# Preparing the first down-projection weight operands during the last up-projection of the FFN

A Trainium2 kernel in Tile, reviewed for correctness before it was run.

## The reference

~~~python
import math
import jax, jax.numpy as jnp
from jax import lax
import numpy as np
D_MODEL = 2048
BATCH = 1
SEQ = 512
DEPTH = 1
DEC_BATCH = 1
DEC_SEQ = 64
PAST_LEN = 128
CHUNK = 64
N_META = 16
Q_BLOCK = 128
EPS = 1e-6
N_DIFF_HEADS = 8
DIFF_HEAD_DIM = 64
DIFF_V_DIM = 2 * DIFF_HEAD_DIM
D_DIFF_QK = N_DIFF_HEADS * 2 * DIFF_HEAD_DIM
D_DIFF = N_DIFF_HEADS * DIFF_V_DIM
DIFF_SCALE = DIFF_HEAD_DIM ** -0.5
N_MLA_HEADS = 8
MLA_NOPE_DIM = 128
MLA_ROPE_DIM = 64
MLA_V_DIM = 128
MLA_Q_LORA = 512
MLA_KV_LORA = 256
D_MLA = N_MLA_HEADS * MLA_V_DIM
MLA_SCALE = (MLA_NOPE_DIM + MLA_ROPE_DIM) ** -0.5
ROPE_THETA = 10000.0
D_MIX = D_DIFF + D_MLA
D_IN = 2 * D_DIFF_QK + D_DIFF + MLA_Q_LORA + MLA_KV_LORA + MLA_ROPE_DIM
OFF_K = D_DIFF_QK
OFF_V = 2 * D_DIFF_QK
OFF_CQ = OFF_V + D_DIFF
OFF_CKV = OFF_CQ + MLA_Q_LORA
OFF_KR = OFF_CKV + MLA_KV_LORA
REL_BUCKETS = 32
REL_MAX_DIST = 128
D_FF = ((8 * D_MODEL // 3 + 255) // 256) * 256
kernel_name = 'hymba_diff_mla_streaming_encoder_step'
def rmsnorm(x, g):
    xf = x.astype(jnp.float32)
    y = xf * lax.rsqrt(jnp.mean(xf * xf, axis=-1, keepdims=True) + EPS)
    return (y * g.astype(jnp.float32)).astype(x.dtype)
def rope(x, pos):
    half = x.shape[-1] // 2
    inv_freq = ROPE_THETA ** (-jnp.arange(half, dtype=jnp.float32) / half)
    ang = pos.astype(jnp.float32)[:, None] * inv_freq[None, :]
    shape = (1, pos.shape[0]) + (1,) * (x.ndim - 3) + (half,)
    cos = jnp.cos(ang).reshape(shape)
    sin = jnp.sin(ang).reshape(shape)
    xf = x.astype(jnp.float32)
    x1, x2 = xf[..., :half], xf[..., half:]
    return jnp.concatenate([x1 * cos - x2 * sin, x1 * sin + x2 * cos], axis=-1).astype(x.dtype)
def t5_bucket(rel):
    nb = REL_BUCKETS // 2
    max_exact = nb // 2
    ret = jnp.where(rel > 0, nb, 0)
    n = jnp.abs(rel)
    large = max_exact + (jnp.log(jnp.maximum(n, 1).astype(jnp.float32) / max_exact)
                         / math.log(REL_MAX_DIST / max_exact) * (nb - max_exact)).astype(jnp.int32)
    large = jnp.minimum(large, nb - 1)
    return ret + jnp.where(n < max_exact, n, large)
def project(h, pos, lp):
    B, L, _ = h.shape
    z = h @ lp['w_in']
    qd = z[..., :OFF_K].reshape(B, L, N_DIFF_HEADS, 2, DIFF_HEAD_DIM)
    kd = z[..., OFF_K:OFF_V].reshape(B, L, N_DIFF_HEADS, 2, DIFF_HEAD_DIM)
    vd = z[..., OFF_V:OFF_CQ].reshape(B, L, N_DIFF_HEADS, DIFF_V_DIM)
    cq = rmsnorm(z[..., OFF_CQ:OFF_CKV], lp['mla_q_norm_g'])
    qm = (cq @ lp['mla_w_uq']).reshape(B, L, N_MLA_HEADS, MLA_NOPE_DIM + MLA_ROPE_DIM)
    qm = jnp.concatenate([qm[..., :MLA_NOPE_DIM], rope(qm[..., MLA_NOPE_DIM:], pos)], axis=-1)
    ckv = rmsnorm(z[..., OFF_CKV:OFF_KR], lp['mla_kv_norm_g'])
    krope = rope(z[..., OFF_KR:], pos)
    return qd, kd, vd, qm, ckv, krope
def expand_latent(ckv, w_ukv):
    B, K, _ = ckv.shape
    kv = (ckv @ w_ukv).reshape(B, K, N_MLA_HEADS, MLA_NOPE_DIM + MLA_V_DIM)
    return kv[..., :MLA_NOPE_DIM], kv[..., MLA_NOPE_DIM:]
def attend_block(qd, qm, qpos, qchunk, kd, vd, km, krope, vm, kpos, kchunk, rel_bias, lam):
    neg = jnp.finfo(jnp.float32).min
    visible = kchunk[None, :] <= qchunk[:, None]
    bias = jnp.moveaxis(rel_bias[t5_bucket(kpos[None, :] - qpos[:, None])], -1, 0).astype(jnp.float32)
    s = jnp.einsum('bqhcd,bkhcd->bhcqk', qd, kd).astype(jnp.float32) * DIFF_SCALE + bias[None, :, None]
    p = jax.nn.softmax(jnp.where(visible, s, neg), axis=-1)
    p = p[:, :, 0] - lam * p[:, :, 1]
    o_d = jnp.einsum('bhqk,bkhe->bqhe', p.astype(vd.dtype), vd)
    qn, qr = qm[..., :MLA_NOPE_DIM], qm[..., MLA_NOPE_DIM:]
    sm = (jnp.einsum('bqhd,bkhd->bhqk', qn, km)
          + jnp.einsum('bqhr,bkr->bhqk', qr, krope)).astype(jnp.float32) * MLA_SCALE
    pm = jax.nn.softmax(jnp.where(visible, sm, neg), axis=-1)
    o_m = jnp.einsum('bhqk,bkhe->bqhe', pm.astype(vm.dtype), vm)
    return o_d, o_m
def blocked_attention(qd, qm, qpos, qchunk, kd, vd, km, krope, vm, kpos, kchunk, rel_bias, lam):
    L = qd.shape[1]
    nb = -(-L // Q_BLOCK)
    pad = nb * Q_BLOCK - L
    def to_blocks(a):
        a = jnp.pad(a, [(0, 0), (0, pad)] + [(0, 0)] * (a.ndim - 2))
        a = a.reshape((a.shape[0], nb, Q_BLOCK) + a.shape[2:])
        return jnp.moveaxis(a, 1, 0)
    def from_blocks(a):
        a = jnp.moveaxis(a, 0, 1)
        return a.reshape((a.shape[0], nb * Q_BLOCK) + a.shape[3:])[:, :L]
    qpos_b = jnp.pad(qpos, (0, pad), mode='edge').reshape(nb, Q_BLOCK)
    qchunk_b = jnp.pad(qchunk, (0, pad), mode='edge').reshape(nb, Q_BLOCK)
    def one_block(blk):
        bqd, bqm, bpos, bchunk = blk
        return attend_block(bqd, bqm, bpos, bchunk, kd, vd, km, krope, vm, kpos, kchunk, rel_bias, lam)
    o_d, o_m = lax.map(one_block, (to_blocks(qd), to_blocks(qm), qpos_b, qchunk_b))
    return from_blocks(o_d), from_blocks(o_m)
def trunk_layer(x, pos, chunk, past, lp, rel_bias, lam_init):
    B, L, _ = x.shape
    h = rmsnorm(x, lp['norm_attn_g'])
    qd, kd, vd, qm, ckv, krope = project(h, pos, lp)
    lamp = lp['diff_lambda'].astype(jnp.float32)
    lam = (jnp.exp(jnp.sum(lamp[0] * lamp[1])) - jnp.exp(jnp.sum(lamp[2] * lamp[3])) + lam_init)
    if past is None:
        km, vm = expand_latent(ckv, lp['mla_w_ukv'])
        o_d, o_m = blocked_attention(qd, qm, pos, chunk, kd, vd, km, krope, vm, pos, chunk, rel_bias, lam)
    else:
        pk, pv, pckv, pkr = past
        P = pk.shape[1]
        kd_all = jnp.concatenate([pk.astype(kd.dtype), kd], axis=1)
        vd_all = jnp.concatenate([pv.astype(vd.dtype), vd], axis=1)
        ckv_all = jnp.concatenate([pckv.astype(ckv.dtype), ckv], axis=1)
        kr_all = jnp.concatenate([pkr.astype(krope.dtype), krope], axis=1)
        past_pos = jnp.arange(P, dtype=jnp.int32)
        kpos = jnp.concatenate([past_pos, pos])
        kchunk = jnp.concatenate([past_pos // CHUNK, chunk])
        km, vm = expand_latent(ckv_all, lp['mla_w_ukv'])
        o_d, o_m = attend_block(qd, qm, pos, chunk, kd_all, vd_all, km, kr_all, vm, kpos, kchunk, rel_bias, lam)
    o_d = rmsnorm(o_d, lp['diff_subln_g']) * (1.0 - lam_init)
    mix = jnp.concatenate([o_d.reshape(B, L, D_DIFF), o_m.reshape(B, L, D_MLA)], axis=-1)
    x = x + mix @ lp['w_out']
    h = rmsnorm(x, lp['norm_ffn_g'])
    x = x + (jax.nn.silu(h @ lp['ffn_w_gate']) * (h @ lp['ffn_w_up'])) @ lp['ffn_w_down']
    return x, (kd, vd, ckv, krope)
def setup_inputs(seed: int = 0) -> dict:
    key = jax.random.key(seed)
    ks = jax.random.split(key, 24)
    f32 = jnp.float32
    def nrm(k, shape, scale):
        return jax.random.normal(k, shape, f32) * scale
    def gain(k, shape):
        return 1.0 + 0.02 * jax.random.normal(k, shape, f32)
    return {
        'x_prompt': nrm(ks[0], (BATCH, SEQ, D_MODEL), 1.0),
        'x_sample': nrm(ks[1], (DEC_BATCH, DEC_SEQ, D_MODEL), 1.0),
        'cache_diff_k': nrm(ks[2], (DEPTH, DEC_BATCH, PAST_LEN, N_DIFF_HEADS, 2, DIFF_HEAD_DIM), 1.0),
        'cache_diff_v': nrm(ks[3], (DEPTH, DEC_BATCH, PAST_LEN, N_DIFF_HEADS, DIFF_V_DIM), 1.0),
        'cache_mla_ckv': nrm(ks[4], (DEPTH, DEC_BATCH, PAST_LEN, MLA_KV_LORA), 1.0),
        'cache_mla_krope': nrm(ks[5], (DEPTH, DEC_BATCH, PAST_LEN, MLA_ROPE_DIM), 1.0),
        'meta_tokens': nrm(ks[6], (N_META, D_MODEL), 1.0),
        'rel_bias': nrm(ks[7], (REL_BUCKETS, N_DIFF_HEADS), 0.5),
        'norm_attn_g': gain(ks[8], (DEPTH, D_MODEL)),
        'w_in': nrm(ks[9], (DEPTH, D_MODEL, D_IN), D_MODEL ** -0.5),
        'diff_lambda': nrm(ks[10], (DEPTH, 4, DIFF_HEAD_DIM), 0.1),
        'diff_subln_g': gain(ks[11], (DEPTH, DIFF_V_DIM)),
        'mla_q_norm_g': gain(ks[12], (DEPTH, MLA_Q_LORA)),
        'mla_w_uq': nrm(ks[13], (DEPTH, MLA_Q_LORA, N_MLA_HEADS * (MLA_NOPE_DIM + MLA_ROPE_DIM)), MLA_Q_LORA ** -0.5),
        'mla_kv_norm_g': gain(ks[14], (DEPTH, MLA_KV_LORA)),
        'mla_w_ukv': nrm(ks[15], (DEPTH, MLA_KV_LORA, N_MLA_HEADS * (MLA_NOPE_DIM + MLA_V_DIM)), MLA_KV_LORA ** -0.5),
        'w_out': nrm(ks[16], (DEPTH, D_MIX, D_MODEL), D_MIX ** -0.5),
        'norm_ffn_g': gain(ks[17], (DEPTH, D_MODEL)),
        'ffn_w_gate': nrm(ks[18], (DEPTH, D_MODEL, D_FF), D_MODEL ** -0.5),
        'ffn_w_up': nrm(ks[19], (DEPTH, D_MODEL, D_FF), D_MODEL ** -0.5),
        'ffn_w_down': nrm(ks[20], (DEPTH, D_FF, D_MODEL), D_FF ** -0.5),
        'final_norm_g': gain(ks[21], (D_MODEL,)),
    }
def reference(x_prompt, x_sample, cache_diff_k, cache_diff_v, cache_mla_ckv, cache_mla_krope,
              meta_tokens, rel_bias, norm_attn_g, w_in, diff_lambda, diff_subln_g,
              mla_q_norm_g, mla_w_uq, mla_kv_norm_g, mla_w_ukv, w_out, norm_ffn_g,
              ffn_w_gate, ffn_w_up, ffn_w_down, final_norm_g):
    B, S, _ = x_prompt.shape
    L = N_META + S
    meta = jnp.broadcast_to(meta_tokens[None].astype(x_prompt.dtype), (B, N_META, D_MODEL))
    xp = jnp.concatenate([meta, x_prompt], axis=1)
    pos_p = jnp.arange(L, dtype=jnp.int32)
    chunk_p = jnp.where(pos_p < N_META, -1, (pos_p - N_META) // CHUNK)
    P = cache_diff_k.shape[2]
    Ds = x_sample.shape[1]
    pos_s = P + jnp.arange(Ds, dtype=jnp.int32)
    chunk_s = pos_s // CHUNK
    xs = x_sample
    rows_p = []
    rows_s = []
    for l in range(DEPTH):
        lp = {
            'norm_attn_g': norm_attn_g[l], 'w_in': w_in[l], 'diff_lambda': diff_lambda[l],
            'diff_subln_g': diff_subln_g[l], 'mla_q_norm_g': mla_q_norm_g[l], 'mla_w_uq': mla_w_uq[l],
            'mla_kv_norm_g': mla_kv_norm_g[l], 'mla_w_ukv': mla_w_ukv[l], 'w_out': w_out[l],
            'norm_ffn_g': norm_ffn_g[l], 'ffn_w_gate': ffn_w_gate[l], 'ffn_w_up': ffn_w_up[l],
            'ffn_w_down': ffn_w_down[l],
        }
        lam_init = 0.8 - 0.6 * math.exp(-0.3 * l)
        xp, rp = trunk_layer(xp, pos_p, chunk_p, None, lp, rel_bias, lam_init)
        past = (cache_diff_k[l], cache_diff_v[l], cache_mla_ckv[l], cache_mla_krope[l])
        xs, rs = trunk_layer(xs, pos_s, chunk_s, past, lp, rel_bias, lam_init)
        rows_p.append(rp)
        rows_s.append(rs)
    y_prompt = rmsnorm(xp[:, N_META:], final_norm_g)
    y_sample = rmsnorm(xs, final_norm_g)
    new_diff_k_prompt = jnp.stack([r[0] for r in rows_p])
    new_diff_v_prompt = jnp.stack([r[1] for r in rows_p])
    new_mla_ckv_prompt = jnp.stack([r[2] for r in rows_p])
    new_mla_krope_prompt = jnp.stack([r[3] for r in rows_p])
    new_diff_k_sample = jnp.stack([r[0] for r in rows_s])
    new_diff_v_sample = jnp.stack([r[1] for r in rows_s])
    new_mla_ckv_sample = jnp.stack([r[2] for r in rows_s])
    new_mla_krope_sample = jnp.stack([r[3] for r in rows_s])
    return (y_prompt, y_sample, new_diff_k_prompt, new_diff_v_prompt, new_mla_ckv_prompt,
            new_mla_krope_prompt, new_diff_k_sample, new_diff_v_sample, new_mla_ckv_sample,
            new_mla_krope_sample)
_drawn_inputs = setup_inputs
def setup_inputs(seed=0):
    import zlib
    import numpy as np
    out = dict(_drawn_inputs(seed))
    spreads = {}
    factors = {'norm_attn_g': 2.822,
     'diff_subln_g': 4.785,
     'mla_q_norm_g': 8.0,
     'mla_kv_norm_g': 2.926,
     'norm_ffn_g': 4.273,
     'final_norm_g': 7.618,
     'cache_diff_k': 8.0,
     'cache_diff_v': 8.0,
     'cache_mla_ckv': 8.0,
     'cache_mla_krope': 8.0}
    for name, (base, spread) in spreads.items():
        noise = np.random.default_rng([zlib.crc32(name.encode()), seed]).standard_normal(out[name].shape)
        drawn = base * np.exp(spread * noise) if base else spread * noise
        out[name] = __import__('jax').numpy.asarray(drawn.astype(out[name].dtype))
    for name, factor in factors.items():
        out[name] = (out[name] * factor).astype(out[name].dtype)
    return out
~~~

## The kernel before

This version passed the check below.

Parts that the change does not touch are left out, as marked.

~~~python
import math
from contextlib import ExitStack
import numpy as np
import concourse.bass as bass
import concourse.tile as tile
from concourse import mybir
from concourse._compat import with_exitstack
F32 = mybir.dt.float32
F32R = mybir.dt.float32r
AF = mybir.ActivationFunctionType
ALU = mybir.AluOpType
AX = mybir.AxisListType
PSUM = bass.MemoryType.PSUM
DRAM = bass.MemoryType.DRAM
P = 128
D = 2048
KC = D // P
SEQ, NM, NS, PAST = 512, 16, 64, 128
OWN = NS + NM
T = OWN + SEQ
TH = T // 2
TP = T + PAST
TQ = NS + SEQ
QH = TQ // 2
KEPT = ((0, NS, 0), (OWN, SEQ, NS))
TPH = TP // 2
H = 8
DH = 64
QL, KVL = 512, 256
FF = 5632
FC = FF // P
EPS = 1e-6
LAM_INIT = 0.8 - 0.6 * math.exp(-0.3 * 0)
MLA_SCALE = (128 + 64) ** -0.5
BIG = 2.0**100
NREL = 656
OFF_K, OFF_V, OFF_CQ, OFF_CKV, OFF_KR = 1024, 2048, 3072, 3584, 3840
WR_BUFS, WH_BUFS, Z_BUFS, OT_BUFS = 2, 2, 3, 4
class Streams:
    def __init__(self):
        self.now = 0.0
        self.live = []
        self.slots = {}
    def bank(self, name, bufs):
        self.slots[name] = [0.0] * bufs
    def take(self, name):
        free = self.slots[name]
        while not free or free[0] > self.now:
            yield max(free[0] - self.now, 0.01) if free else 0.1
        free.pop(0)
    def give(self, name, delay):
        self.slots[name].append(self.now + delay)
        self.slots[name].sort()
    def spawn(self, rank, gen, after=()):
        e = dict(rank=rank, gen=gen, ready=self.now, after=list(after), done=False)
# ... lines 56 to 93 left out
):
    nc = tc.nc
    V, S, G = nc.vector, nc.scalar, nc.gpsimd
    st = Streams()
    PE = OrderedTensorEngine(tc, st)
    cp = ctx.enter_context(tc.tile_pool(name="cp", bufs=1, reuse_waits="tile"))
    dp = ctx.enter_context(tc.tile_pool(name="dp", bufs=1, space=DRAM))
    wp_cm = tc.tile_pool(name="wp", bufs=2, side="right", reuse_waits="tile")
# ... lines 102 to 107 left out
    def const(name, shape, src):
        t = cp.tile(shape, F32, name=name)
# ... lines 110 to 114 left out
    def sub_lo(lo, src, hi):
        V.tensor_tensor(lo, src, f32(hi), op=ALU.subtract)
    def split(hi, lo, src):
        S.activation(hi, src, AF.Copy)
        sub_lo(lo, src, hi)
# ... lines 120 to 128 left out
    def weights(src, kcs, cols, dup=False, pool=None):
        pool = pool or wp
        wr = pool.tile([P, kcs, cols], F32, name="wr", tag="wr", bufs=WR_BUFS)
# ... lines 132 to 137 left out
        wh = pool.tile([P, kcs, cols], F32R, name="wh", tag="wh", bufs=WH_BUFS)
        wl = pool.tile([P, kcs, cols], F32R, name="wl", tag="wl", bufs=WH_BUFS)
        split(wh, wl, wr)
        return wh, wl
    def mm3(outs, wh, wl, xh, xl, start, stop):
        n = len(outs)
        for p, (w, x) in enumerate(((wh, xh), (wh, xl), (wl, xh))):
            for i in range(n):
                PE.matmul(outs[i], w, x[i], start=start and p == 0, stop=stop and p == 2)
    def halves(ap):
        n = ap.shape[1] // 2
# ... lines 149 to 166 left out
    def probabilities_times_values(pt_b, p5, pm, vm, vkeys, vown, vpast, pool, tbank, pso, pace, done, bufs, transposed):
        def evac(name, src, rows, cols):
            hi = pool.tile([P, cols], F32R, name=name + "h", tag="pkh", bufs=bufs)
            lo = pool.tile([P, cols], F32R, name=name + "l", tag="pkl", bufs=bufs)
            split(hi[0:rows], lo[0:rows], src[0:rows, 0:cols])
            return hi, lo
        def times_values(n, p, c0):
            (vh, vl), (ph, pl) = vkeys[n], p
            for m, (a, b) in enumerate(((vh, ph), (vh, pl), (vl, ph))):
                PE.matmul(po[:, c0:512], a, b, start=False, stop=(n == 3 and m == 2))
        yield from st.take("po")
        po = pso.tile([P, 512], F32, name="po", tag="po")
# ... lines 179 to 216 left out
        p5h = pool.tile([P, 2, NS], F32R, name="p5h")
        p5l = pool.tile([P, 2, NS], F32R, name="p5l")
        split(p5h, p5l, tp[:, 0:2 * P].rearrange("p (a b) -> p a b", a=2)[:, :, 0:NS])
        transposed["done"] = True
        for a in last:
# ... lines 222 to 227 left out
        po5 = pso.tile([P, 512], F32, name="po", tag="po")
# ... lines 229 to 238 left out
    xspill = dp.tile([KC, P, TQ], F32, name="xspill")
    x1spill = dp.tile([KC, P, TQ], F32, name="x1spill")
    x2spill = dp.tile([KC, P, TQ], F32, name="x2spill")
    opspill = dp.tile([FC // 2, P, 8, 2, QH], F32, name="opspill")
    mspill = dp.tile([KC, P, TQ], F32, name="mspill")
    trow = dp.tile([H, NREL], F32, name="trow")
    tsk = dp.tile([H, P, NREL], F32, name="tsk")
    def skewed(h, first, rows, cols):
        return bass.AP(tsk.tensor, tsk.offset + h * P * NREL + first, [[NREL - 1, rows], [1, cols]])
    with ExitStack() as ph:
        xp_cm = tc.tile_pool(name="xp", bufs=1, side="right", reuse_waits="tile")
        xp = xp_cm.__enter__()
        az = ph.enter_context(tc.tile_pool(name="az", bufs=1, reuse_waits="tile"))
        pj = ph.enter_context(tc.tile_pool(name="pj", bufs=2, space=PSUM, reuse_waits="tile"))
        pss = ExitStack()
        wide = pss.enter_context(tc.tile_pool(name="pss", bufs=2, space=PSUM, reuse_waits="tile"))
        second = {}
        def pjt():
            return pj.tile([P, 2, 512], F32, name="ps", tag="ps")
        def sbig(name="sp"):
            return wide.tile([P, 2, 512], F32, name=name, tag="sp")
        def sbank(name="sp"):
            return second["bank"].tile([P, 512], F32, name=name, tag="sp")
        def tbank(name="tp"):
            return pst.tile([P, 512], F32, name=name, tag="tp")
        def ztile(name="z"):
            return az.tile([P, T], F32, name=name, tag="z", bufs=Z_BUFS)
        xh = [xp.tile([P, T], F32R, name=f"xh{k}") for k in range(KC)]
        xl = [xp.tile([P, T], F32R, name=f"xl{k}") for k in range(KC)]
        xs1 = list(zip(xh, xl))
        rb = az.tile([P, T], F32, name="rb", tag="rb")
        lamv = az.tile([P, 2], F32, name="lamv")
        ones_r = cp.tile([P, P], F32R, name="ones")
# ... lines 272 to 275 left out
        with tc.tile_pool(name="xn", bufs=1, reuse_waits="tile") as xn:
            first_gain = xn.tile([KC, P], F32, name="first_gain")
            S.dma_start(first_gain, g_attn.rearrange("(c p) -> c p", p=P))
            ssp = az.tile([P, 6, 4], F32, name="ssp")
            V.memset(ssp, 1.0)
            junk = xn.tile([P, 512], F32, name="junk")
            xt_in = {}
            def load_x(cg):
                cs = slice(cg * 512, (cg + 1) * 512)
                for j in (0, 1, 2, 3, 5):
                    o, n = tok[j]
                    t = xn.tile([P, 1 + (j == 3), 512], F32, name="xn", tag=f"xn{j}", bufs=3)
                    second_queue = S.dma_start if cg == 0 and j in (1, 2, 5) else load
                    if j == 0:
                        load(t[0:NS, 0], x_sample[:, cs])
# ... lines 291 to 315 left out
            def load_both(c, start):
                raw[c] = wp.tile([P, 8, P], F32, name="wr", tag="wr", bufs=WR_BUFS)
# ... lines 318 to 320 left out
            def split_both(c):
                wh = wp.tile([P, 8, P], F32R, name="wh", tag="wh", bufs=WH_BUFS)
                wl = wp.tile([P, 8, P], F32R, name="wl", tag="wl", bufs=WH_BUFS)
                split(wh, wl, raw[c])
                both[c] = wh, wl
            def project_both(kc):
# ... lines 327 to 344 left out
            lamt = xn.tile([P, 4, DH], F32, name="lamt")
# ... lines 346 to 349 left out
            gA = cp.tile([P, KC], F32, name="gA")
# ... lines 351 to 358 left out
            ss = az.tile([P, 6], F32, name="ss")
            rc = az.tile([P, 6], F32, name="rc")
# ... lines 361 to 363 left out
            lprod = xn.tile([P, 2, DH], F32, name="lprod")
            lsum = xn.tile([P, 2], F32, name="lsum")
# ... lines 366 to 373 left out
        pst = ph.enter_context(tc.tile_pool(name="pst", bufs=1, space=PSUM, reuse_waits="tile"))
        pso = ph.enter_context(tc.tile_pool(name="pso", bufs=1, space=PSUM, reuse_waits="tile"))
        psv = pss.enter_context(tc.tile_pool(name="psv", bufs=1, space=PSUM, reuse_waits="tile"))
        zl = ph.enter_context(tc.tile_pool(name="zl", bufs=1, reuse_waits="tile"))
        zx = ph.enter_context(tc.tile_pool(name="zx", bufs=1, reuse_waits="tile"))
        ap_cm = tc.tile_pool(name="ap", bufs=1, reuse_waits="tile")
        ap = ap_cm.__enter__()
        qs = [[[ap.tile([P, T], F32R, name=f"q{i}{c}{s}") for s in "hl"] for c in range(2)] for i in range(2)]
        pt_b = [ap.tile([P, NM + P * (b + 1)], F32, name=f"p{b}") for b in range(4)]
        pmt = ap.tile([80, 512], F32R, name="pm")
        vmt = [ap.tile([80, P], F32R, name=f"vm{i}") for i in range(2)]
        for t in [pmt] + vmt:
            G.memset(f32(t), 0.0)
        p5 = ap.tile([P, 2 * P], F32, name="p5")
        G.memset(p5, 0.0)
        def natural(src32, dst_p, dst_s, keep):
# ... lines 390 to 393 left out
            na = ap.tile([P, 4, P], F32, name="na", tag="na")
# ... lines 395 to 401 left out
            nb = ap.tile([OWN, P], F32, name="nb", tag="nb")
# ... lines 403 to 407 left out
        def keys(h, z, kk):
            c = slice(h * P, (h + 1) * P)
            ck = ap.tile([P, P], F32, name="ck", tag="ck", bufs=2)
# ... lines 411 to 431 left out
        def values(h, z, vh, vl):
            c = slice(h * P, (h + 1) * P)
            cv = ap.tile([P, P], F32, name="cv", tag="ck", bufs=2)
            load(cv, cache_v[:, c])
            split(vh[:, 5, :], vl[:, 5, :], cv)
            yield 1.2
            def keep(na, nb):
                split(vh[:, 1:5, :], vl[:, 1:5, :], na)
                stack_own(vh[:, 0, :], nb[0:NS])
                meta_values(vmt[h % 2], nb[NS:OWN])
# ... lines 442 to 444 left out
        gT = cp.tile([P, rows], F32, name="gT")
# ... lines 446 to 448 left out
        def diff_attend(h, kk, vh, vl):
            if h + 2 < H:
                skew(h + 2)
            bias = ap.tile([P, 528], F32, name="bias")
            load(bias, skewed(h, 127, P, 528))
            G.memset(bias[0:64, 464:528], -BIG)
            bias5 = ap.tile([NS, P + NS], F32, name="bias5")
            load(bias5, skewed(h, 399, NS, P + NS))
            yield 3.0
            for b in range(5):
                ls = ap.tile([P, 2], F32, name="ls", tag="ls", bufs=4)
# ... lines 460 to 463 left out
                for c in range(2):
                    nm = ap.tile([P, 2], F32, name="nm", tag="nm", bufs=4)
                    e = ap.tile([P, 528], F32, name="e", tag="e", bufs=3)
# ... lines 467 to 492 left out
            o32 = zx.tile([P, TQ], F32, name="o32", tag="o32")
# ... lines 494 to 498 left out
            sq = ap.tile([P, TQ], F32, name="sq")
            r = ap.tile([P, TQ], F32, name="r")
            S.activation(sq, o32, AF.Square)
            sqh = ap.tile([P, TQ], F32R, name="sqh", tag="pkh", bufs=2)
            sql = ap.tile([P, TQ], F32R, name="sql", tag="pkl", bufs=2)
            split(sqh, sql, sq)
            yield 4.5
            for i in range(2):
# ... lines 507 to 524 left out
        qsum = zx.tile([P, T], F32, name="qsum", tag="qsum")
        keyed, turned, projected = (dict(done=False) for _ in range(3))
        def projections():
# ... lines 528 to 535 left out
            def new_keys(h, ps):
# ... lines 537 to 539 left out
                kk[h % 2] = [ap.tile([P, TP], F32R, name=f"kk{c}", bufs=2) for c in range(2)]
                stack_keys(kk[h % 2], slice(PAST, TP), z)
                nat[2 * h] = st.spawn(0, keys(h, z, kk[h % 2]))
            def bias_table():
                oh = [zl.tile([32, NREL // 2], F32, name=f"oh{i}", tag=f"zl{i}") for i in range(2)]
                trs = [zl.tile([H, NREL // 2], F32, name=f"trs{i}", tag=f"zl{2 + i}") for i in range(2)]
                rbt = zl.tile([32, H], F32, name="rbt", tag="zl4")
                gains = zl.tile([P, P], F32, name="gains", tag="zl5")
# ... lines 548 to 559 left out
                banks = [tbank("ptr"), pso.tile([P, 512], F32, name="ptr", tag="po")]
# ... lines 561 to 573 left out
            def first_rows():
# ... lines 575 to 577 left out
                banks = [tbank("prb"), pso.tile([P, 512], F32, name="prb", tag="po")]
# ... lines 579 to 593 left out
            for h in range(H):
# ... lines 595 to 605 left out
                else:
                    ps = psv.tile([P, 2, 512], F32, name="ps")
# ... lines 608 to 616 left out
                else:
                    pss.close()
                    second["bank"] = pss.enter_context(tc.tile_pool(name="psb", bufs=2, space=PSUM, reuse_waits="tile"))
                vh = ap.tile([P, 6, P], F32R, name="vh", bufs=2)
                vl = ap.tile([P, 6, P], F32R, name="vl", bufs=2)
# ... lines 622 to 625 left out
            for i in (4, 5, 6, 0, 1, 2, 3):
# ... lines 627 to 635 left out
                zs[i] = (zx if i == 6 else zl).tile([P, T], F32, name=f"zl{i}", tag=f"zl{i}")
# ... lines 637 to 663 left out
        def second_part():
            yield [keyed]
            ap_cm.__exit__(None, None, None)
            mx = second["mx"] = ph.enter_context(tc.tile_pool(name="mx", bufs=1, reuse_waits="tile"))
            for name, shape, src in (("rot", [P, P], c_rot), ("cos", [P, T], c_cos), ("sin", [P, T], c_sin)):
                second[name] = mx.tile(shape, F32, name=name)
                G.dma_start(second[name], src)
            cn = mx.tile([P, 2, P], F32, name="cn")
            load(cn, cache_ckv.rearrange("p (a c) -> p a c", a=2))
            rn = mx.tile([P, 2, 64], F32, name="rn")
            for i in range(2):
                load(rn[:, i, :], cache_kr)
            second["rk"] = [mx.tile([P, TP], F32R, name=f"rk{s}") for s in "hl"]
            second["c"] = [mx.tile([P, 2, TP], F32R, name=f"c{s}") for s in "hl"]
            second["kr"] = mx.tile([P, T], F32, name="kr")
            mo = ph.enter_context(tc.tile_pool(name="mo", bufs=1, reuse_waits="tile"))
            mixh.extend(mo.tile([P, TQ], F32R, name=f"mxh{h}") for h in range(H))
            mixl.extend(mo.tile([P, TQ], F32R, name=f"mxl{h}") for h in range(H))
# ... lines 682 to 691 left out
            aq.append(ph.enter_context(tc.tile_pool(name="aq", bufs=1, side="right", reuse_waits="tile")))
# ... lines 693 to 696 left out
            shared["pm"] = aq[0].tile([80, 512], F32R, name="pm")
            shared["vm"] = aq[0].tile([80, 2 * P], F32R, name="vm")
            shared["p5"] = [aq[0].tile([P, 2 * P], F32, name=f"p5{i}") for i in range(2)]
# ... lines 700 to 716 left out
        def latents(cn, rn):
            mx = second["mx"]
            (rkh, rkl), (ch, cl), kr = (second[n] for n in ("rk", "c", "kr"))
            for i in range(2):
                split(ch[:, i, PAST:TP], cl[:, i, PAST:TP], zs[4 + i])
            yield 9.0
            yield from rope(kr, zs[6])
# ... lines 724 to 727 left out
            for i in range(2):
                PE.transpose(pk[:, (1 + i) * P:(2 + i) * P], cn[:, i, :], ident)
            split(rkh[:, 0:P], rkl[:, 0:P], pk[:, 0:P])
            split(ch[:, :, 0:P], cl[:, :, 0:P], pk[:, P:3 * P].rearrange("p (a b) -> p a b", a=2))
            st.give("tp", 3.0)
            split(rkh[:, PAST:TP], rkl[:, PAST:TP], kr)
            yield 3.0
            for j in range(5):
# ... lines 736 to 741 left out
                nn = mx.tile([P, 320], F32, name="nn", bufs=2)
# ... lines 743 to 755 left out
        def query_latents():
            cqh = [aq[0].tile([P, T], F32R, name=f"cqh{i}") for i in range(4)]
            cql = [aq[0].tile([P, T], F32R, name=f"cql{i}") for i in range(4)]
# ... lines 759 to 763 left out
            second["rsq"] = rsq = az.tile([P, T], F32, name="rsq", tag="rb")
# ... lines 765 to 775 left out
        def mix_out():
            for i in range(KC):
# ... lines 778 to 785 left out
                x = zx.tile([P, T], F32, name="xo", tag="zl6" if i % 2 else "qsum")[:, 0:TQ]
# ... lines 787 to 815 left out
        def feed():
# ... lines 817 to 819 left out
            wr = second["mx"].tile(shape, F32, name="mr", tag="mr", bufs=2)
            for k in range(shape[1]):
                load(wr[:, k], src[:, k])
            wh = second["mx"].tile(shape, F32R, name="mh", tag="mh", bufs=2)
            wl = second["mx"].tile(shape, F32R, name="ml", tag="ml", bufs=2)
            split(wh, wl, wr)
            ready.append((wh, wl))
        def rotary_queries(j):
# ... lines 828 to 835 left out
            for i in range(2):
                if j % 2:
                    rq.append(aq[0].tile([P, T], F32R, name=f"rq{i}"))
                else:
                    rq.append(zl.tile([P, T], F32R, name=f"rq{i}", tag=f"zl{4 + i}"))
# ... lines 841 to 844 left out
        def pair_values(j):
            wh, wl = ready.pop(0)
            ch, cl = second["c"]
            vh = aq[0].tile([P, 6, 2 * P], F32R, name="vh")
            vl = aq[0].tile([P, 6, 2 * P], F32R, name="vl")
            for i, (o, n) in enumerate([(PAST, OWN)] + [(PAST + OWN + P * t, P) for t in range(4)] + [(0, P)]):
# ... lines 851 to 858 left out
                else:
                    split(vh[0:n, i, :], vl[0:n, i, :], pv[0:n, 0:256])
                st.give("tp", 2.0 if i else 2.6)
                yield 0.5
            feed()
            valued[j].update(done=True, v=(vh, vl))
        def queries_keys(h):
            z = yield from q_project(*ready.pop(0), "zn")
            feed()
            qnh = zl.tile([P, T], F32R, name="qnh", tag=f"zl{h % 2}")
            qnl = zl.tile([P, T], F32R, name="qnl", tag=f"zl{2 + h % 2}")
            split(qnh, qnl, z)
            yield 0.5
            wh, wl = ready.pop(0)
# ... lines 873 to 881 left out
            kmh = aq[0].tile([P, TP], F32R, name="kmh", bufs=2)
            kml = aq[0].tile([P, TP], F32R, name="kml", bufs=2)
            kv3 = lambda t: t.rearrange("p (a b) -> p a b", a=2)
            split(kv3(kmh), kv3(kml), ps[:, :, 0:TPH])
            st.give("ps", 2.5)
            return (qnh, qnl), (kmh, kml)
        def latent_attend(h, qn, km):
            i = h % 2
            pb = [aq[0].tile([P, NM + P * (b + 1)], F32, name=f"p{b}", bufs=2) for b in range(4)]
            p5 = shared["p5"][i]
            yield 2.0
            for b in range(5):
# ... lines 894 to 898 left out
                nm = aq[0].tile([P, 2], F32, name="nm", tag="nm", bufs=4)
                ls = aq[0].tile([P, 2], F32, name="ls", tag="ls", bufs=4)
                e = aq[0].tile([P, 528], F32, name="e", tag="e", bufs=2)
                sps = []
                for m, (l, r) in enumerate(cuts):
                    yield from st.take("sp")
                    sp = sbank()
                    for a, (q, k) in enumerate(((qh, kh), (qh, kl), (ql, kh), (rq[i], rkh), (rq[i], rkl))):
                        PE.matmul(sp[0:n, 0:r - l], q[:, q0:q0 + n], k[:, k0 + l:k0 + r], start=a == 0, stop=a == 4)
                    if b < 4 and r == W:
                        V.memset(sp[0:64, r - l - 64:r - l], -BIG)
                    V.tensor_reduce(nm[0:n, m:m + 1], sp[0:n, 0:r - l], axis=AX.X, op=ALU.max, negate=True)
# ... lines 911 to 930 left out
            o32 = zx.tile([P, TQ], F32, name="o32", tag="o32")
# ... lines 932 to 959 left out
    PE = nc.tensor
    wp_cm.__exit__(None, None, None)
    def pool(name, side="left"):
        cm = tc.tile_pool(name=name, bufs=1, side=side, reuse_waits="tile")
# ... lines 964 to 966 left out
    rb2 = rw.tile([P, TQ], F32, name="rb2")
    sq2 = rw.tile([P, TQ], F32, name="sq2")
    operands = {}
    ORDER = (1, 2, 4, 5, 6, 3, 7)
    CHAIN = ((1, "a"), (5, "b"), (6, "a"), (2, "c"), (7, "a"), (3, "b"), (4, "a"))
    WIDE = ((1, "a"), (2, "c"), (4, "d"), (5, "b"), (6, "a"), (3, "b"), (7, "a"))
    def operand(m, p, src):
        hl = bc.tile([P, 2, QH], F32R, name=f"b{p}_{m}")
# ... lines 975 to 980 left out
    def token_operands(pool, m, b1, b2):
        b11, b12, b21, b22 = quarters(b1, b2)
        def sum_tile():
            return pool.tile([P, QH], F32, name="bs", tag="bs", bufs=2)
# ... lines 985 to 989 left out
        G.tensor_tensor(t, b12, b11, op=ALU.subtract)
        operand(m, 5, t)
        yield
        G.tensor_tensor(t, b22, t, op=ALU.subtract)
        operand(m, 6, t)
        yield
        G.tensor_tensor(t, b21, t, op=ALU.subtract)
        operand(m, 4, t)
        yield
        operand(m, 3, b22)
        yield
        t = sum_tile()
        G.tensor_tensor(t, b22, b12, op=ALU.subtract)
        operand(m, 7, t)
        yield
    def load_raw(pool, src, r0, nk, c0, bufs, tag="raw", start=load):
        r = pool.tile([P, nk, 256], F32, name="raw", tag=tag, bufs=bufs)
        start(r, src[r0:r0 + nk * P, c0:c0 + 256].rearrange("(k p) c -> p k c", p=P))
        return r
    pm = ctx.enter_context(tc.tile_pool(name="pm", bufs=8, space=PSUM, reuse_waits="tile"))
    def pmt():
        return pm.tile([P, 512], F32, name="m", tag="m")
    def winograd(wpool, spool, raws, slots, take, banks=None, engine=V, step=lambda: None, stag=("ws", 3),
                 chain=()):
        first, last = not banks, take is not None
        banks = {} if banks is None else banks
        def split_weights(n, srcs):
            wh = wpool.tile([P, n, P], F32R, name="wh", tag="wh", bufs=2)
            wl = wpool.tile([P, n, P], F32R, name="wl", tag="wl", bufs=2)
            k = 0
            for s in srcs:
                split(wh[:, k:k + s.shape[1], :], wl[:, k:k + s.shape[1], :], s)
                k += s.shape[1]
            return wh, wl
        def subtotal(n, engine, op, xs, ys):
            w = spool.tile([P, n, P], F32, name="ws", tag=stag[0], bufs=stag[1])
            k = 0
            for i in range(max(len(xs), len(ys))):
                m = min(x[i].shape[1] for x in (xs, ys) if len(x) > i)
                pick = lambda z: z[i] if len(z) > i and z[i].shape[1] == m else z[0][:, k:k + m, :]
                engine.tensor_tensor(w[:, k:k + m, :], pick(xs), pick(ys), op=op)
                k += m
            return w
        vs = [r.rearrange("p (m t) (f c) -> p t f m c", t=2, f=2) for r in raws]
        n = sum(v.shape[3] for v in vs)
        a11, a12, a21, a22 = ([v[:, t, f] for v in vs] for f in range(2) for t in range(2))
        sums = {}
        def lhs(p):
            if p in (1, 2, 4):
                return split_weights(n, {1: a11, 2: a12, 4: a22}[p])
            if p == 5:
                s = sums[1] = subtotal(n, G, ALU.add, a21, a22)
            elif p == 6:
                s = sums[2] = subtotal(n, engine, ALU.subtract, [sums[1]], a11)
            elif p == 3:
                s = subtotal(n, V, ALU.subtract, a12, [sums[2]])
            else:
                s = subtotal(n, G, ALU.subtract, a11, a21)
            return split_weights(n, [s])
        shared = {}
        for p, name in chain or [(p, p) for p in ORDER]:
            new = name not in shared
            if first:
                shared[name] = banks[p] = shared[name] if not new else pmt()[:, 0:QH]
            wh, wl = lhs(p)
            for k in range(n):
                hi, lo = operands[slots[k], p]
                for x in (hi, lo):
                    PE.matmul(banks[p], wh[:, k, :], x, start=first and new and k == 0 and x is hi, stop=False,
                              skip_group_check=not new)
            for k in range(n):
                hi, lo = operands[slots[k], p]
                PE.matmul(banks[p], wl[:, k, :], hi, start=False, stop=last and k == n - 1,
                          skip_group_check=not new)
            if last:
                take(p, banks)
            step()
    ma, close_ma = pool("ma", "right")
    mx, close_mx = pool("mx")
    mixh, mixl = [], []
    for h in range(H):
        m = ma.tile([P, TQ], F32, name="x", tag="x", bufs=3)
        load(m, mspill[8 + h])
        mixh.append(mx.tile([P, TQ], F32R, name=f"mh{h}"))
        mixl.append(mx.tile([P, TQ], F32R, name=f"ml{h}"))
        split(mixh[h], mixl[h], m)
    ws = {}
    def fetch(n):
        if n < 2 * KC:
            i, r0 = n // 2, 1024 + n % 2 * 512
            ws[n] = weights(w_out[r0:r0 + 512, i * P:(i + 1) * P].rearrange("(k p) c -> p k c", p=P), 4, P, pool=ma)
    for n in range(2):
        fetch(n)
    for i in range(KC):
        x = ma.tile([P, TQ], F32, name="x", tag="x", bufs=3)
        load(x, x1spill[i])
        ps = [pmt()[:, 0:QH] for _ in range(2)]
        for hf in range(2):
            wh, wl = ws.pop(2 * i + hf)
            for k in range(4):
                mm3(ps, wh[:, k, :], wl[:, k, :],
# ... lines 1091 to 1094 left out
        xg = ma.tile([P, TQ], F32, name="xg", tag="xg", bufs=2)
# ... lines 1096 to 1109 left out
    fr, close_fr = pool("fr")
    fw, close_fw = pool("fw")
    banks0 = {}
    winograd(fw, ma, [raw0], range(4), None, banks0, stag=("wr", WR_BUFS))
    close_ma()
    fb, close_fb = pool("fb", "right")
    def squad(dtype=F32):
        return fr.tile([P, 4, QH], dtype, name="s", tag="s", bufs=1)
    def combined(c11, c12, c21, c22, chain):
        s4 = None if chain else squad()
        s = {}
        copied = {1: c11, 5: c22, 6: c12, 4: c21}
        added = {2: (c11,), 7: (c22,) if chain is CHAIN else (c22, c21), 3: (c12,)}
        def take_sums(p, banks):
            if p in copied:
                S.activation(copied[p], banks[p], AF.Copy)
            else:
                for c in added[p]:
                    V.tensor_tensor(c, c, banks[p], op=ALU.add)
        if chain:
            return take_sums
        def take(p, banks):
# ... lines 1132 to 1147 left out
    def builder(m0, count, plain, by_product=False):
        places = {1: 0, 2: 1, 4: 2, 5: 3} if plain else {1: 0, 2: 2, 3: 3, 5: 4, 6: 5, 4: 6, 7: 7}
        todo = [(m, p) for m in range(m0, m0 + count) for p in places]
        if by_product:
            order = [p for p, _ in CHAIN]
            todo.sort(key=lambda mp: order.index(mp[1]))
        for m, p in todo:
            hl = bc.tile([P, 2, QH], F32R, name=f"b{p}_{m % 8}")
# ... lines 1156 to 1160 left out
            hi = squad(F32R)
            for k in range(4):
                S.activation(hi[:, k], src[:, k], AF.Copy)
                V.tensor_tensor(src[:, k].bitcast(F32R), src[:, k], f32(hi[:, k]), op=ALU.subtract)
                yield
            store(opspill[m, :, first:first + 4, 0], f32(hi))
            store(opspill[m, :, first:first + 4, 1], src)
    def token_norm():
        for i in range(2):
            pq = pmt()
            PE.matmul(pq[:, 0:QH], ones, sq2[:, i * QH:(i + 1) * QH], start=True, stop=True)
            V.tensor_scalar(sq2[:, i * QH:(i + 1) * QH], pq[:, 0:QH], 1.0 / D, EPS, op0=ALU.mult, op1=ALU.add)
        rsqrt(rb2, sq2)
        yield
    def gated(g):
        for f in range(2):
            V.tensor_tensor(g[:, f, :], g[:, f, :], rb2, op=ALU.mult)
            S.activation(g[:, f, :], g[:, f, :], AF.Silu)
            G.tensor_tensor(g[:, f, :], g[:, f, :], rb2, op=ALU.mult)
    blocks = [4, 4, 4, 4, 4, 2]
    turn = 0
    norm = token_norm()
    spilling = iter(())
    start = builder(0, blocks[0], False, True)
    for u in range(FC // 2):
        out = {}
        for which, wsrc in (("g", w_gate), ("u", w_up)):
            first = turn == 0
            raws = []
            for hf in range(2):
                if turn:
                    rp, bufs = (rw, 1) if turn % 3 == 0 else (fr, 2)
                    raws.append(load_raw(rp, wsrc, hf * 1024, 8, u * 256, bufs))
                turn += 1
            c = fb.tile([P, 2, TQ], F32, name="c", tag="c" + which, bufs=2)
            chain = () if first else CHAIN if u == FC // 2 - 1 and which == "u" else WIDE
            take = combined(*quarters(c[:, 0, :], c[:, 1, :]), chain)
            if u == FC // 2 - 1 and which == "u":
                raw_down = load_raw(fr, w_down, 0, 2 * blocks[0], 0, 2, start=G.dma_start)
            products = [0]
            def step():
                products[0] += 1
                if which == "u" or products[0] > 4:
                    next(spilling, None)
                if u == 0 and which == "u":
                    next(norm, None)
                if u == FC // 2 - 1 and which == "u":
                    if products[0] < 5:
                        for _ in range(blocks[0]):
                            next(start, None)
            if first:
                winograd(fw, fb, raws, range(4, 8), take, banks0, step=step)
            else:
                winograd(fw, fb, raws, range(8), take, step=step, chain=chain)
            out[which] = c
            if u and which == "g":
                gated(c)
        g, w = out["g"], out["u"]
        if u == 0:
            gated(g)
        for f in range(2):
            G.tensor_tensor(w[:, f, :], w[:, f, :], g[:, f, :], op=ALU.mult)
        parts = [(0, w.rearrange("p f (h c) -> p (f h) c", h=2))]
        if u < FC // 2 - blocks[-1]:
            b11, b12, b21, b22 = quarters(w[:, 0, :], w[:, 1, :])
            t = g.rearrange("p f (h c) -> p (f h) c", h=2)
            G.tensor_tensor(t[:, 0, :], b12, b11, op=ALU.subtract)
            G.tensor_tensor(t[:, 1, :], b22, t[:, 0, :], op=ALU.subtract)
            G.tensor_tensor(t[:, 2, :], b21, t[:, 1, :], op=ALU.subtract)
            G.tensor_tensor(t[:, 3, :], b22, b12, op=ALU.subtract)
            parts.append((4, t))
        for _ in spilling:
            pass
        spilling = spill_operands(u, parts)
    for _ in spilling:
        pass
    close_fb()
    close_rw()
    close_fw()
    yp, close_yp = pool("yp", "right")
    for tag, dtype, bufs in (("wh", F32R, 2), ("ot", F32, OT_BUFS), ("wl", F32R, 2), ("ws", F32, 3)):
        yp.tile([P, 4, P], dtype, name=tag, tag=tag, bufs=bufs)
    yy, close_yy = pool("yy", "right")
    y = [yy.tile([P, TQ], F32, name=f"y{i}") for i in reversed(range(KC))][::-1]
    def plain_rows(m0, n, d, hs, slots, done):
        banks = {(f, h): pmt()[:, 0:QH] for f in range(2) for h in hs}
        r = load_raw(fr, w_down, m0 * 256, 2 * n, d * 256, 2)
        for g in range(0, n, 2):
            for f in range(2):
                wh = yp.tile([P, 4, P], F32R, name="wh", tag="wh", bufs=2)
                wl = yp.tile([P, 4, P], F32R, name="wl", tag="wl", bufs=2)
                split(wh, wl, r[:, 2 * g:2 * g + 4, f * P:(f + 1) * P])
                for k in range(4):
                    m = slots[g + k // 2]
                    ops = [operands[m, ((1, 2), (4, 5))[k % 2][h]] for h in hs]
                    mm3([banks[f, h] for h in hs], wh[:, k, :], wl[:, k, :], [o[0] for o in ops],
                        [o[1] for o in ops], g + k == 0, g + k == n + 1)
        for f in range(2):
            for h in hs:
                c = y[2 * d + f][:, h * QH:(h + 1) * QH]
                V.tensor_tensor(c, c, banks[f, h], op=ALU.add)
                done(2 * d + f, h)
    def down_rows(m0, n, d, slots, step):
        raws = [load_raw(fr, w_down, m0 * 256, 2 * n, d * 256, 2) if m0 + d else raw_down]
        y11, y12, y21, y22 = quarters(y[2 * d], y[2 * d + 1])
        parts = {1: (y11,), 5: (y22,), 6: (y12,), 2: (y11,), 7: (y22,), 3: (y12,), 4: (y21,)}
        def take(p, banks):
            for c in parts[p]:
                V.tensor_tensor(c, c, banks[p], op=ALU.add)
        winograd(yp, yp, raws, slots, take, step=step, chain=CHAIN)
    tok = [[(0, NS), (NS, P), (192, 96)], [(QH, P), (416, P), (544, 32)]]
    sqs = {}
    s4 = squad()
    def squares(i, h):
        c = y[i][:, h * QH:(h + 1) * QH]
        if i == 0:
            sqs[h] = s4[:, h]
            G.tensor_tensor(sqs[h], c, c, op=ALU.mult)
        else:
            t = s4[:, 2 + i % 2]
            G.tensor_tensor(t, c, c, op=ALU.mult)
            G.tensor_tensor(sqs[h], sqs[h], t, op=ALU.add)
        S.activation(c, c, AF.Copy, scale=gE[:, i:i + 1])
    def finish(h, ahead):
        groups = [(q, j) for q in range(4) for j in range(3)]
        def turned(q, j):
            o, n = tok[h][j]
            ps = pmt()
            for k in range(4):
                PE.transpose(ps[0:n, k * P:(k + 1) * P], y[q * 4 + k][:, o:o + n], ident)
            return ps
        held = []
        for g in groups[:ahead]:
# ... lines 1294 to 1296 left out
        vc = yp.tile([P, 3], F32, name=f"vc{h}")
        rc = yp.tile([P, 3], F32, name=f"rc{h}")
# ... lines 1299 to 1305 left out
        for i, (q, j) in enumerate(groups):
            o, n = tok[h][j]
            ps = held.pop(0) if held else turned(q, j)
            ot = yp.tile([P, 4, P], F32, name="ot", tag="ot", bufs=OT_BUFS).rearrange("p a b -> p (a b)")
# ... lines 1310 to 1320 left out
    for bi, n in enumerate(blocks):
        slots = [(first + k) % 8 for k in range(n)]
        if bi + 1 < len(blocks):
            build = builder(first + n, blocks[bi + 1], bi + 2 == len(blocks))
            def step():
                if bi == 0:
                    for _ in range(blocks[0]):
                        next(start, None)
                next(build, None)
            for d in range(KC // 2):
                if bi == 0:
                    for i in (2 * d, 2 * d + 1):
                        load(y[i], x2spill[i])
                down_rows(first, n, d, slots, step)
            for _ in build:
                pass
        else:
            before = iter(())
            for h in range(2):
                for d in range(KC // 2):
                    plain_rows(first, n, d, (h,), slots, squares)
                    if d:
                        for _ in range(2):
# ... lines 1344 to 1352 left out
BUCKET_STARTS = (8, 12, 16, 23, 32, 46, 64, 91)
def bucket(rel):
    n = abs(rel)
    b = n if n < 8 else 7 + sum(n >= s for s in BUCKET_STARTS)
    return b + (16 if rel > 0 else 0)
def shape_constants():
# ... lines 1359 to 1364 left out
    ang = pos[None, :] * np.tile(inv.astype(np.float32), 4)[:, None]
# ... lines 1366 to 1372 left out
_INS = {
# ... lines 1374 to 1379 left out
_OUTS = [
# ... lines 1381 to 1386 left out
_CONSTS = ["onehot", "cos", "sin", "rot", "ident", "kmask", "qmask"]
def kernel(**inputs):
# ... lines 1389 to 1392 left out
    def add(name, a):
        arrays[name] = a
        args.append(nc.dram_tensor(name, a.shape, mybir.dt.from_np(a.dtype), kind="ExternalInput").ap())
# ... lines 1396 to 1399 left out
    for i, (shape, _) in enumerate(_OUTS):
        args.append(nc.dram_tensor(f"out_{i}", shape, F32, kind="ExternalOutput").ap())
# ... lines 1402 to 1406 left out
~~~

## The change

The change takes weight preparation off the start of the FFN down projection. While the last up-projection product chain is finishing, it forms the first weight sum from `raw_down` and splits the operands of products 1 and 5 into high and low parts. It passes these through a `made` dictionary to the first `winograd` call of `down_rows`. TensorE can then start the down projection without waiting for fresh sums and splits.

~~~diff
--- before.py
+++ after.py
@@ -1009,9 +1009,9 @@
     pm = ctx.enter_context(tc.tile_pool(name="pm", bufs=8, space=PSUM, reuse_waits="tile"))
     def pmt():
         return pm.tile([P, 512], F32, name="m", tag="m")
     def winograd(wpool, spool, raws, slots, take, banks=None, engine=V, step=lambda: None, stag=("ws", 3),
-                 chain=()):
+                 chain=(), made=None):
         first, last = not banks, take is not None
         banks = {} if banks is None else banks
         def split_weights(n, srcs):
             wh = wpool.tile([P, n, P], F32R, name="wh", tag="wh", bufs=2)
@@ -1033,9 +1033,13 @@
         vs = [r.rearrange("p (m t) (f c) -> p t f m c", t=2, f=2) for r in raws]
         n = sum(v.shape[3] for v in vs)
         a11, a12, a21, a22 = ([v[:, t, f] for v in vs] for f in range(2) for t in range(2))
         sums = {}
+        if made:
+            sums[1] = made["sum"]
         def lhs(p):
+            if made and p in made:
+                return made[p]
             if p in (1, 2, 4):
                 return split_weights(n, {1: a11, 2: a12, 4: a22}[p])
             if p == 5:
                 s = sums[1] = subtotal(n, G, ALU.add, a21, a22)
@@ -1180,8 +1184,11 @@
     blocks = [4, 4, 4, 4, 4, 2]
     turn = 0
     norm = token_norm()
     spilling = iter(())
+    made = {}
+    def down_part(t, f):
+        return raw_down.rearrange("p (m t) (f c) -> p t f m c", t=2, f=2)[:, t, f]
     start = builder(0, blocks[0], False, True)
     for u in range(FC // 2):
         out = {}
         for which, wsrc in (("g", w_gate), ("u", w_up)):
@@ -1207,13 +1214,21 @@
                 if u == FC // 2 - 1 and which == "u":
                     if products[0] < 5:
                         for _ in range(blocks[0]):
                             next(start, None)
+                    if products[0] == 5:
+                        made["sum"] = fb.tile([P, 8, P], F32, name="ws", tag="ws", bufs=3)[:, 0:4]
+                        G.tensor_tensor(made["sum"], down_part(1, 0), down_part(1, 1), op=ALU.add)
             if first:
                 winograd(fw, fb, raws, range(4, 8), take, banks0, step=step)
             else:
                 winograd(fw, fb, raws, range(8), take, step=step, chain=chain)
             out[which] = c
+            if u == FC // 2 - 1 and which == "u":
+                for p, src in ((1, down_part(0, 0)), (5, made["sum"])):
+                    wh, wl = (fw.tile([P, 8, P], F32R, name=n, tag=n, bufs=2)[:, 0:4] for n in ("wh", "wl"))
+                    split(wh, wl, src)
+                    made[p] = wh, wl
             if u and which == "g":
                 gated(c)
         g, w = out["g"], out["u"]
         if u == 0:
@@ -1266,9 +1281,9 @@
         parts = {1: (y11,), 5: (y22,), 6: (y12,), 2: (y11,), 7: (y22,), 3: (y12,), 4: (y21,)}
         def take(p, banks):
             for c in parts[p]:
                 V.tensor_tensor(c, c, banks[p], op=ALU.add)
-        winograd(yp, yp, raws, slots, take, step=step, chain=CHAIN)
+        winograd(yp, yp, raws, slots, take, step=step, chain=CHAIN, made=None if m0 + d else made)
     tok = [[(0, NS), (NS, P), (192, 96)], [(QH, P), (416, P), (544, 32)]]
     sqs = {}
     s4 = squad()
     def squares(i, h):
~~~

## The check

The check is the build for the chip, then a run in the instruction-level simulator with its race detector on. The run must end, and the outputs must be finite and agree with the reference within bounds. The ways it can end:

A. it passes
B. a data race: two accesses to the same memory (SBUF, PSUM or DRAM) that nothing orders, a PSUM bank conflict among them
C. a semaphore race: a wait that different increments can meet, or an increment or clear that is not ordered with a wait and can change what the wait sees
D. deadlock or hang: instructions wait on each other for ever, whether the build finds the cycle, the simulator stops, or the run times out
E. NaN or inf turns up in an output or on the way
F. wrong values: finite, but they differ from the reference by more than the check allows
G. a read of memory that was never written or still holds another tile's data, or an access out of bounds
H. the build refuses the kernel: no space, an operand or instruction that the hardware rules do not allow, or a check of the builder such as low-precision accumulation
I. the chip stops the program with an error

## The review, before the run

**Which block is which.** `winograd` unpacks `a11, a12, a21, a22` from `([v[:, t, f] for v in vs] for f in range(2) for t in range(2))`. Here `f` is the outer loop and `t` the inner one:
- a11 is (t0, f0).
- a12 is (t1, f0).
- a21 is (t0, f1).
- a22 is (t1, f1).

This fits the algebra. `t` is the contraction tile and `f` the output block, and product 2 pairs a12 with b21.

The old product 5 used `subtotal(n, G, ALU.add, a21, a22)`, which is (t0,f1)+(t1,f1). The new code uses the same rearrange and `[:, t, f]`, but adds `down_part(1, 0)` and `down_part(1, 1)`. Those are (t1,f0) and (t1,f1), so the result is a12+a22. The correct second argument order would be `down_part(0, 1)`. `down_part(0, 0)` for product 1 is unaffected, because its indices are equal.

**Effect of the wrong sum.** Let E = a12 − a21, T1 = b12 − b11 and T2 = b22 − T1. S1 and S2 gain E, and S4 loses E.
- Product 5 gains E·T1, product 6 gains E·T2, and product 3 loses E·b22.
- y11 = P1+P2 is clean.
- y12 = P1+P6+P5+P3 gains E(T1+T2−b22) = 0, so it is clean.
- y21 gains E·T2.
- y22 gains E(T1+T2) = E·b22.

So `y[1]`, output features 128 to 255, is wrong for every token, both sample and prompt.

Size: with `norm_ffn_g` near 4.27, the gated activations have spread near 13. E·b22 sums 512 terms with weights of spread 1/75 times √2, which gives about 5.5. The y21 error is about √3 larger. The complete FFN contribution has spread near 13. These are large finite errors in 128 of 2048 features of both `y_prompt` and `y_sample`.

**Tiles used after their pool closes.** This is the second doubtful place. `made[1]` and `made[5]` live in `fw`, and `made["sum"]` lives in `fb`. All three are read after `close_fb()` and `close_fw()`.
- `yp` and `yy` need about 59.4 KB, and `fw`+`rw`+`fb` free about 59.9 KB, so `yy` does overlay these tiles.
- A tile's release depends on all its accessors, and `reuse_waits="tile"` makes the overlaying writes wait on that release.
- The product 1 and 5 matmuls need operands built earlier and no `y`. A delayed `load(y[0], ...)` therefore closes no cycle; only `take` needs `y`.
- The subtraction that makes S2 reads `made["sum"]` and writes a `yp` "ws" slot. By the tag sizes, that slot lies outside the old `fb` "ws" area.
- If the builder rejects late readers, the failure would come earlier, as H, D or G.

**Slots of "ws" in `fb` (3).** At `products[0] == 5` the chain has run 1, 5, 6, 2, 7. S1 is dead, S2 is live until S4, and S3 is dead after its split. The sum and S4 take the two freed slots from the free pool. A strict ring would put S4 on S2's slot and deadlock, but slots come from whichever are free.

**Slots of "wh"/"wl" in `fw` (2 each).** The two prepared pairs fill them exactly, and nothing else allocates there before the close.

**Reads of `raw_down`.** It is loaded before the last product chain, into the `fr` slot that chain does not use: turn 86 takes `fr` and turn 87 takes `rw`. The GpSimd add, the split and the later S2 are ordinary tracked readers.

**Shapes and dtypes.** `raw_down` has 8 row tiles, so n = 4. The `[:, 0:4]` views of `[P, 8, P]` match it. `split` writes F32R as before.

**Selection.** `None if m0 + d else made` hands the dictionary only to block 0, d = 0.

**PSUM.** Chains, start flags and banks are unchanged. GpSimd touches only SBUF.

**Least trust:** the `made["sum"]` add.

A 4%, B 3%, C 1%, D 7%, E 1%, F 74%, G 4%, H 5%, I 1%.

Forecast: F

## The result

The version deadlocked.

~~~text
DeadlockException: Deadlock detected!
Tile raw_22072 (needed by I-22073, InstDMACopy from kernel.py::105) is waiting for a slot of tag 'raw' (without tag= or offset=, a tile's tag is its name) of pool 'fr' (bufs=2); all of that tag's slots are held by raw_21447, raw_21924.
Tile b1_0_22922 (needed by I-22923, InstDMACopy from kernel.py::105) is waiting for a slot of tag 'b1_0' (without tag= or offset=, a tile's tag is its name) of pool 'bc' (bufs=1); all of that tag's slots are held by b1_0_21483.
Tile b2_0_22944 (needed by I-22945, InstDMACopy from kernel.py::105) is waiting for a slot of tag 'b2_0' (without tag= or offset=, a tile's tag is its name) of pool 'bc' (bufs=1); all of that tag's slots are held by b2_0_21606.
Tile b3_0_22965 (needed by I-22966, InstDMACopy from kernel.py::105) is waiting for a slot of tag 'b3_0' (without tag= or offset=, a tile's tag is its name) of pool 'bc' (bufs=1); all of that tag's slots are held by b3_0_21802.
Tile b5_0_22985 (needed by I-22986, InstDMACopy from kernel.py::105) is waiting for a slot of tag 'b5_0' (without tag= or offset=, a tile's tag is its name) of pool 'bc' (bufs=1); all of that tag's slots are held by b5_0_21526.
Tile b6_0_23006 (needed by I-23007, InstDMACopy from kernel.py::105) is waiting for a slot of tag 'b6_0' (without tag= or offset=, a tile's tag is its name) of pool 'bc' (bufs=1); all of that tag's slots are held by b6_0_21566.
Tile b4_0_23027 (needed by I-23028, InstDMACopy from kernel.py::105) is waiting for a slot of tag 'b4_0' (without tag= or offset=, a tile's tag is its name) of pool 'bc' (bufs=1); all of that tag's slots are held by b4_0_21831.
Tile b7_0_23046 (needed by I-23047, InstDMACopy from kernel.py::105) is waiting for a slot of tag 'b7_0' (without tag= or offset=, a tile's tag is its name) of pool 'bc' (bufs=1); all of that tag's slots are held by b7_0_21778.
Tile b1_1_23068 (needed by I-23069, InstDMACopy from kernel.py::105) is waiting for a slot of tag 'b1_1' (without tag= or offset=, a tile's tag is its name) of pool 'bc' (bufs=1); all of that tag's slots are held by b1_1_21485.
Tile b3_1_23111 (needed by I-23112, InstDMACopy from kernel.py::105) is waiting for a 
  line 1417, in kernel: with tile.TileContext(nc) as tc:
~~~

## The repair

A later version passed the same check. Against the failing version:

~~~diff
--- before.py
+++ after.py
@@ -1028,22 +1028,22 @@
                 m = min(x[i].shape[1] for x in (xs, ys) if len(x) > i)
                 pick = lambda z: z[i] if len(z) > i and z[i].shape[1] == m else z[0][:, k:k + m, :]
                 engine.tensor_tensor(w[:, k:k + m, :], pick(xs), pick(ys), op=op)
                 k += m
             return w
         vs = [r.rearrange("p (m t) (f c) -> p t f m c", t=2, f=2) for r in raws]
         n = sum(v.shape[3] for v in vs)
         a11, a12, a21, a22 = ([v[:, t, f] for v in vs] for f in range(2) for t in range(2))
         sums = {}
-        if made:
-            sums[1] = made["sum"]
         def lhs(p):
             if made and p in made:
+                if p == 5:
+                    sums[1] = subtotal(n, G, ALU.add, a21, a22)
                 return made[p]
             if p in (1, 2, 4):
                 return split_weights(n, {1: a11, 2: a12, 4: a22}[p])
             if p == 5:
                 s = sums[1] = subtotal(n, G, ALU.add, a21, a22)
             elif p == 6:
                 s = sums[2] = subtotal(n, engine, ALU.subtract, [sums[1]], a11)
             elif p == 3:
                 s = subtotal(n, V, ALU.subtract, a12, [sums[2]])
@@ -1209,21 +1209,21 @@
                 products[0] += 1
                 if which == "u" or products[0] > 4:
                     next(spilling, None)
                 if u == 0 and which == "u":
                     next(norm, None)
                 if u == FC // 2 - 1 and which == "u":
                     if products[0] < 5:
                         for _ in range(blocks[0]):
                             next(start, None)
-                    if products[0] == 5:
+                    if products[0] == 6:
                         made["sum"] = fb.tile([P, 8, P], F32, name="ws", tag="ws", bufs=3)[:, 0:4]
-                        G.tensor_tensor(made["sum"], down_part(1, 0), down_part(1, 1), op=ALU.add)
+                        G.tensor_tensor(made["sum"], down_part(0, 1), down_part(1, 1), op=ALU.add)
             if first:
                 winograd(fw, fb, raws, range(4, 8), take, banks0, step=step)
             else:
                 winograd(fw, fb, raws, range(8), take, step=step, chain=chain)
             out[which] = c
             if u == FC // 2 - 1 and which == "u":
                 for p, src in ((1, down_part(0, 0)), (5, made["sum"])):
                     wh, wl = (fw.tile([P, 8, P], F32R, name=n, tag=n, bufs=2)[:, 0:4] for n in ("wh", "wl"))
                     split(wh, wl, src)
~~~

## Which parts matter

Each of these was run through the same check:

- only the part of the repair at lines 1037 to 1041 (from `if made:`) of the failing version: gave wrong values ("output 0 (1, 512, 2048): relative error 1.527e-01 (under 2e-2 is asked for); farthest at (0, 426, 236): 23.284404754638672 for 2.9988763332366943 / output 1 (1, 64, 2048): relative error 1.512e-05 (under 2e-2 is asked for); farthest at (0, 58, 1952): -5.844160079956055 for -5.845984935760498 / output 2 (1, 1, 528, 8, 2, 64): relative error 4.545e-07 (under 2e-2 is asked for); farthest at (0, 0, 195, 0, 1, 39): 0.5155215859413147 for 0.5155304074287415")
- only the part of the repair at lines 1218 to 1220 (from `if products[0] == 5:`) of the failing version: deadlocked, as before

## Why

**The fault.** `made["sum"]` is a tile of pool `fb`. The change reads it again after `close_fb()`, through `sums[1] = made["sum"]`. The reader is product 6 of the first `down_rows` call: `subtotal(n, engine, ALU.subtract, [sums[1]], a11)`. That subtraction writes a new "ws" tile of `yp`, a pool opened after `fb`, `rw` and `fw` had given back their space.

**Order in the code.**
1. `raw_down` is loaded.
2. The last up chain runs, and `made["sum"]` is written during it.
3. The pools close, and `yp` and `yy` open.
4. In d = 0, products 1 and 5 run from `made`, then the subtraction.
5. d = 1 and d = 2 load their own raw tiles.

The sum's space is released only after the subtraction. If the subtraction's destination waits for that release, it waits for itself.

**Reading the message.** Every waiter printed is a victim further on.
- Counting tiles and instructions from one counter, `raw_21447` is `raw_down`. Its load, one bank, two weight tiles, four split instructions, 24 matmuls, one copy and two spill instructions lead exactly to `b1_0_21483`, the first tile of `start`.
- The same count, taken on from `b3_0_21802`, makes the subtraction number 21813 and meets `b4_0_21831` exactly. It reaches `raw_21924` as the raw tile of d = 1.
- `raw_22072` is therefore d = 2. It waits for `raw_down`, whose readers in d = 0 come after or at the subtraction, and for d = 1 behind it.
- The first seven `b…` waiters come in the order 1, 2, 3, 5, 6, 4, 7 of a builder without `by_product`, with m % 8 = 0. They are prefetch for a later block, waiting for the operands `start` loaded for block 0, which is stuck.

**What the parts decide.** The first part alone removes the deadlock. It rebuilds the sum by `subtotal` inside `yp` when product 5 is asked for, so the old tile's last reader is its split before the pools close. The second part alone still deadlocks, so neither the trigger at 5 nor the index order causes it. The matmul operands in `fw` are also read after their pool closes. They stay there in the repair, and it passes, so a late read is not fatal by itself.

**The overlay.** Suppose `rw` and then `fb` are stacked from the right edge, with tags in order of first call. Then `rw` takes 12,800 bytes and tag "cg" 9,216, so `fb`'s "ws" starts at 22,016. The `yp` tags take 4,096 + 8,192 + 4,096 + 6,144 = 22,528, so its "ws" reaches 512 bytes into that range.

**A second fault, hidden by the first.** `down_part(1, 0)` is a12 where a21 is wanted. With the first part alone the build succeeds and output 0 is off by 1.527e-01, farthest at feature 236. Output 1 is right. There only the product 5 operand is wrong, because the later sums are rebuilt correctly. `down_part(0, 1)` is a21, and the full repair, which has it, passes.

Both parts together are a cure and do not merely silence the check; they cost one extra GpSimd add. Moving the trigger from 5 to 6 was never tried by itself. The first part clears the deadlock with 5, so the move is not needed for that. The first part plus only the index correction is not run.

**Not settled.** The message is cut off and shows no waiter for the subtraction's slot. The exact slots, the side of `rw` and the rule behind `reuse_waits` are not shown. A path through `load(y[0], ...)` and `take` ahead of the subtraction on VectorE would need `y[0]` over the sum and that engine order kept; it is not excluded by a run.

## On a chip

The deadlock does no harm on a chip, because the build stops at `with tile.TileContext(nc) as tc:` and produces no program. The swapped block index would do harm: it is plain arithmetic, and the run of the first part alone shows wrong finite numbers in the simulator. This rests on the tool messages and the code.

## The review in hindsight

The review named the swapped index, and the run of the first part bears out its kind. That fault was real but came second: the build stopped before any value existed, so F was the wrong letter, with D at 7%.

It did reach the right place, "Tiles used after their pool closes", and cleared it with two steps. "A delayed `load(y[0], ...)` therefore closes no cycle" was argued for the matmuls, which do not write into the reopened space. The subtraction does. For it the review said "By the tag sizes, that slot lies outside the old `fb` "ws" area" and gave no sums. The tile sizes in the code, stacked from the right edge as supposed above, put `yp`'s "ws" area up to 22,528 bytes and `fb`'s "ws" area from 22,016, so the areas overlap.

An instruction that reads a tile of a closed pool and writes a tile of the pool laid over it should have been treated as a possible self-wait. The review also put sample rows among the wrong ones; the full wrong sum never ran, so that is untested.

## What to carry to other kernels

When a change carries a tile past the close of its pool, list each late reader and ask where that reader writes. A reader whose output lives in the pool that reuses the space can wait for its own completion; here recomputing the value in the new pool removed the deadlock. Lay out both pools in bytes before calling them disjoint. A deadlock at build time can hide a second fault in the values, so repairing it is no proof that the arithmetic is right.
